# A change to a kernel

A Trainium2 kernel in raw Bass. Each change is traced through the code before it is run; then its result is given, and at the end why.

## The inputs

From the reference program:

~~~python
D_MODEL = 1024
BATCH = 1
SEQ = 512
DEPTH = 4
N_MIXERS = 3
EXPAND = 2
D_INNER = EXPAND * D_MODEL
CONF_KERNEL = 31
SHORT_KERNEL = 3
FOX_HEADS = 16
FOX_HEAD_DIM = D_INNER // FOX_HEADS
Q_BLOCK = 128
NORM_EPS = 1e-6
N_A = (DEPTH + 2) // 3
N_B = (DEPTH + 1) // 3
N_C = DEPTH // 3
DEPTH_2 = 1
HEAD_DIM = 64
N_HEADS_A = 8
N_IDX_HEADS = 8
IDX_DIM = 32
TOPK_TOKENS = 256
N_HEADS_B = 8
N_KV_GROUPS_B = 2
HEADS_PER_GROUP = N_HEADS_B // N_KV_GROUPS_B
CMP_BLOCK = 32
CMP_STRIDE = 16
CMP_HIDDEN = 128
SLC_BLOCK = 64
N_SLC_BLOCKS = 16
WINDOW = 512
FORCED_SCORE = 1.0e4
N_BUCKETS = 32
MAX_DISTANCE = 128
D_FF = 4 * D_MODEL
Q_BLOCK_A = 128
Q_BLOCK_B = 64
EPS = 1e-6
W_QA = N_HEADS_A * HEAD_DIM
W_KA = HEAD_DIM
W_VA = HEAD_DIM
W_QI = N_IDX_HEADS * IDX_DIM
W_KI = IDX_DIM
W_WI = N_IDX_HEADS
W_QB = N_HEADS_B * HEAD_DIM
W_KVB = 6 * N_KV_GROUPS_B * HEAD_DIM
W_GB = 3 * N_HEADS_B
W_GATE = 2 * D_MODEL
_drawn_inputs = setup_inputs
def setup_inputs(seed=0):
    out = dict(first_inputs(seed))
    for name, value in second_inputs(seed + 1).items():
        if name != "x":
            out[name + "_2"] = value
    return out
def setup_inputs(seed=0):
    import zlib
    import numpy as np
    out = dict(_drawn_inputs(seed))
    spreads = {}
    factors = {'a_conv_b': 3.935,
     'a_ln_b': 7.112,
     'b_q_norm': 3.692,
     'b_k_norm': 4.119,
     'norm_mix_2': 5.909,
     'cmp_pe_k_2': 8.0,
     'cmp_pe_v_2': 4.081,
     'norm_mlp_2': 3.504,
     'norm_final_2': 2.719}
    for name, (base, spread) in spreads.items():
        noise = np.random.default_rng([zlib.crc32(name.encode()), seed]).standard_normal(out[name].shape)
        drawn = base * np.exp(spread * noise) if base else spread * noise
        out[name] = __import__('jax').numpy.asarray(drawn.astype(out[name].dtype))
    for name, factor in factors.items():
        out[name] = (out[name] * factor).astype(out[name].dtype)
    return out
~~~

## The kernel

This version passes the check below. Parts that the changes do not touch are left out, as marked.

~~~python
from contextlib import ExitStack
import numpy as np
import concourse.bass as bass
from concourse import mybir
ALU = mybir.AluOpType
ACT = mybir.ActivationFunctionType
F32 = mybir.dt.float32
F32R = mybir.dt.float32r
P = 128
T = 512
NB = T // P
D = 1024
KD = D // P
E = 2048
KE = E // P
EPS = 1e-6
# ... lines 17 to 23 stand in the diff
def flat(waits):
    for w in waits:
        if w is None:
            continue
        if isinstance(w, list):
            yield from flat(w)
        else:
            yield w
class Queue:
    def __init__(self, sem):
        self.sem, self.n, self.ops, self.seen = sem, 0, [], {}
    def wait(self, *waits):
        for sem, value in flat(waits):
            if self.seen.get(sem, 0) < value:
                self.seen[sem] = value
                self.ops.append((None, sem, value))
    def do(self, fn, *waits):
        self.wait(*waits)
        self.n += 1
        self.ops.append((fn, self.sem, 1))
        return (self.sem, self.n)
# ... lines 45 to 47 left out
    def dma(self, out, in_, line, *waits):
        self.wait(*waits)
        line.n += 16
        self.ops.append((lambda e: e.dma_start(out, in_), line.sem, 16))
        return (line.sem, line.n)
    def play(self, eng):
        for fn, sem, value in self.ops:
            if fn is None:
                eng.wait_ge(sem, value)
            elif sem is None:
# ... lines 58 to 60 left out
class Line:
    def __init__(self, sem):
        self.sem, self.n = sem, 0
class Bank:
    def __init__(self, t):
        self.t, self.free = t, []
# ... lines 67 to 70 left out
def build_program(nc, x, a_norm, a_w_in, a_conv_w, a_conv_b, a_ln_g, a_ln_b, a_w_out, b_norm,
# ... lines 72 to 75 left out
    with ctx:
        def sb(name, cols, dt=F32):
            return ctx.enter_context(nc.sbuf_tensor(name, [P, cols], dt))
# ... lines 79 to 82 left out
        X = sb("X", KD * T)
        WR = sb("WR", 2 * 2048)
        HH = sb("HH", 8 * T, F32R)
        HL = sb("HL", 8 * T, F32R)
        WH = sb("WH", 2 * 2048, F32R)
        WL = sb("WL", 2 * 2048, F32R)
        identr = sb("identr", P, F32R)
        causr = sb("causr", P, F32R)
# ... lines 91 to 96 stand in the diff
        SM = sb("SM", 512)
        HT = sb("HT", 2 * T)
        SQ = sb("SQ", 2 * T)
        DG = sb("DG", 2 * T)
        AR = sb("AR", 21500)
        banks = [Bank(ctx.enter_context(nc.psum_tensor(f"ps{i}", [P, T], F32))) for i in range(8)]
# ... lines 103 to 109 left out
        def t3(ap, a):
            return ap.rearrange("p (a b) -> p a b", a=a)
        def xs(k):
            return X[:, k * T:(k + 1) * T]
        def ar(o, n=T):
            return AR[:, o:o + n]
        small_at = [0]
        def small(n):
            if small_at[0] + n > 512:
                small_at[0] = 0
            o = small_at[0]
            small_at[0] += n
            return SM[:, o:o + n]
        def mms(group, *waits):
            pe.wait(*waits)
            for n, (o, l, r, st, sp_) in enumerate(group):
                fn = lambda e, o=o, l=l, r=r, st=st, sp_=sp_: e.matmul(
                    o, l, r, start=st, stop=sp_, skip_group_check=True)
                if n == len(group) - 1:
                    return pe.do(fn)
                pe.quiet(fn)
        def transposes(group, *waits):
            pe.wait(*waits)
            for n, (o, i, idn) in enumerate(group):
                fn = lambda e, o=o, i=i, idn=idn: e.transpose(o, i, idn)
                if n == len(group) - 1:
                    return pe.do(fn)
                pe.quiet(fn)
        def activ(o, i, f, *waits, **kw):
            return act.do(lambda e: e.activation(o, i, f, **kw), *waits)
        def copy_a(o, i, *waits, **kw):
            return activ(o, i, ACT.Copy, *waits, **kw)
        def tt(q, o, a, b, op, *waits):
            return q.do(lambda e: e.tensor_tensor(o, a, b, op), *waits)
        def ts(q, o, a, s1, s2, op0, op1, *waits):
            if op1 is None:
                return q.do(lambda e: e.tensor_scalar(o, a, s1, None, op0), *waits)
            return q.do(lambda e: e.tensor_scalar(o, a, s1, s2, op0, op1), *waits)
        def stt(o, a, s, b, op0, op1, *waits):
            return dve.do(lambda e: e.scalar_tensor_tensor(o, a, s, b, op0, op1), *waits)
        def copy_v(o, i, *waits):
            return dve.do(lambda e: e.tensor_copy(o, i), *waits)
        def copy_p(o, i, *waits):
            return pool.do(lambda e: e.tensor_copy(o, i), *waits)
        specs = []
        def cols(w, *runs):
            specs.append(("in", w, runs))
        def rows(w, k0):
# ... lines 158 to 163 stand in the diff
            for i in range(KE // 2):
                cols(a_w_in[j], (2 * E + 256 * i, 256))
            for k in range(0, KE, 2):
                rows(a_w_out[j], k)
        layer_a_chunks(0)
        cols(b_w_in[0], (4 * E, 16))
# ... lines 170 to 177 stand in the diff
        for i in range(KE):
            cols(c_w_in[0], (2 * E + i * P, P), (i * P, P))
            cols(c_w_in[0], (E + i * P, P), (3 * E + i * P, P))
        for k in range(0, KE, 2):
            rows(c_w_out[0], k)
        layer_a_chunks(1)
        w2in = w_in[0]
        KV = 1448
        cols(w2in, (KV, 256))
        cols(w2in, (640, 256))
        cols(w2in, (512, 64), (512, 64), (896, 32), (896, 32), (896, 32), (896, 32))
        cols(w2in, (KV + 384, 128), (576, 64), (928, 8))
# ... lines 190 to 202 left out
        for i in range(16):
            cols(w_mlp_in[0], (256 * i, 256))
# ... lines 205 to 208 left out
        def halves(kind, tile, i, width):
            t = tile[:, (i % 2) * 2048:(i % 2 + 1) * 2048]
            if kind == "in":
                t = t.rearrange("p (k c) -> p k c", k=8)
                if width <= 128:
                    return [t[:, :, 0:width]]
                return [t[:, :, 0:128], t[:, :, 128:width]]
# ... lines 216 to 221 stand in the diff
                return
            kind, w, what = specs[i]
            c = chunks[i] = Chunk()
            slot = WR[:, (i % 2) * 2048:(i % 2 + 1) * 2048]
            before = chunks[i - 2].taken if i >= 2 else []
            c.width = 256
            if kind == "in":
                dst = slot.rearrange("p (k c) -> p k c", k=8)
                src = w.rearrange("(k p) n -> p k n", p=P)
                o = 0
                for c0, n in what:
                    c.landed = sp.dma(dst[:, :, o:o + n], src[:, :, c0:c0 + n], l_w[i % 2], before)
                    o += n
                c.width = o
            elif kind == "out":
# ... lines 237 to 243 stand in the diff
                return
            c, kind = chunks[i], specs[i][0]
            last = chunks[i - 2].used if i >= 2 else []
            raw = halves(kind, WR, i, c.width)
            c.hi, c.lo = halves(kind, WH, i, c.width), halves(kind, WL, i, c.width)
            c.ready = []
            for r, h, l in zip(raw, c.hi, c.lo):
                a = copy_a(h, r, c.landed, last)
                b = tt(pool, l, r, h, ALU.subtract, a, last)
                c.ready.append([a, b])
            c.taken = [a, b]
            load(i + 2)
        def next_chunk():
            i = at[0]
            at[0] += 1
            if i == 0:
                split(0)
            split(i + 1)
            return chunks[i]
        ready_h = [None] * 8
        def hs(tile, k, sl=slice(0, T)):
            return tile[:, k * T + sl.start:k * T + sl.stop]
        def gemm(c, half, o, *waits):
            group = []
            for k in range(8):
                for n, (w, h) in enumerate(((c.hi, HH), (c.hi, HL), (c.lo, HH))):
                    group.append((o, w[half][:, k, :], hs(h, k), k == 0 and n == 0, k == 7 and n == 2))
            pe.wait(c.ready[half], *waits)
            for k in range(8):
                last = mms(group[3 * k:3 * k + 3], ready_h[k])
            return last
        def gemm_tokens(c, half, tb, o, *waits):
            group = []
            sl = slice(tb * P, (tb + 1) * P)
            for k in range(8):
                for n, (h, w) in enumerate(((HH, c.hi), (HL, c.hi), (HH, c.lo))):
                    group.append((o, hs(h, k, sl), w[half][:, k, :], k == 0 and n == 0, k == 7 and n == 2))
            return mms(group, c.ready[half], ready_h, *waits)
        def rsqrt_small(src, n, scale, use_ln, *waits):
            v, s, y, a, b, c, r = (small(n) for _ in range(7))
            t0 = ts(dve, v, src, scale, EPS, ALU.mult, ALU.add, *waits)
            if use_ln:
                t1 = activ(s, v, ACT.Ln, t0)
                t2 = activ(y, s, ACT.Exp, t1, scale=-0.5)
            else:
                t1 = activ(s, v, ACT.Sqrt, t0)
                t2 = dve.do(lambda e: e.reciprocal(y, s), t1)
            t3_ = tt(dve, a, y, v, ALU.mult, t2)
            t4 = tt(dve, b, a, y, ALU.mult, t3_)
            t5 = ts(dve, c, b, -0.5, 1.5, ALU.mult, ALU.add, t4)
            return r, tt(dve, r, y, c, ALU.mult, t5), t0
        sq_free = [None, None]
        dg_free = [None, None]
        counts = {"sq": 0, "dg": 0, "ht": 0}
        ht_free = [None, None]
        def sq_slot():
            i = counts["sq"] % 2
            counts["sq"] += 1
            return i, SQ[:, i * T:(i + 1) * T]
# ... lines 303 to 316 stand in the diff
        def mean_square(bank):
            for k in range(KD):
                i, sq = sq_slot()
                a = activ(sq, xs(k), ACT.Square, x_ready[k], sq_free[i])
                sq_free[i] = t = column_sums(bank[:, 0:NB], sq, k == 0, k == KD - 1, a, bank.free)
            return rsqrt_small(bank[:, 0:NB], NB, 1.0 / D, False, t)
        def normalise(g):
# ... lines 324 to 330 stand in the diff
                ht = HT[:, i * T:(i + 1) * T]
                m = stt(ht, xs(k), g[:, k:k + 1], bc[:, :], ALU.mult, ALU.mult, b, ht_free[i], x_ready[k])
                a = copy_a(hs(HH, k), ht, m, h_free[0])
                l = tt(dve if k % 2 == 0 else pool, hs(HL, k), ht, hs(HH, k), ALU.subtract, a, m, h_free[0])
                ht_free[i] = [a, l]
                ready_h[k] = [a, l]
            bc.free = [m]
        def project(nk, tile):
            slot_free = [h_free[0]] * 8
            c = None
            for k in range(nk):
                src, made = tile(k)
# ... lines 343 to 347 left out
                for n in range(8):
                    sl = slice(n * P, (n + 1) * P)
                    b = banks[n]
                    t = mms([(b[:, :], c.hi[k % 2][:, sl], hs(HH, s), k == 0, False),
                             (b[:, :], c.hi[k % 2][:, sl], hs(HL, s), False, False),
                             (b[:, :], c.lo[k % 2][:, sl], hs(HH, s), False, k == nk - 1)],
                            c.ready[k % 2], a, l, b.free if k == 0 else None)
                    if k == nk - 1:
                        x_ready[n] = tt(dve, xs(n), xs(n), b[:, :], ALU.add, t)
                        b.free = [x_ready[n]]
                slot_free[s] = t
                c.used = t
# ... lines 360 to 371 stand in the diff
        xin = ar(0, NB * D)
        sA, sB = ar(4096, P), ar(4224, P)
        sC = ar(4352, 8 * P)
        va = {}
        o = 0
# ... lines 377 to 417 left out
        b.free = [v2]
        for j in range(2):
# ... lines 420 to 422 left out
            v3 = copy_v(CW[:, j * 496:(j + 1) * 496], b[:, 0:496], t)
            b.free = [v3]
        vecs = [v1, v2, v3]
        b1, b2 = banks[4], banks[6]
# ... lines 427 to 429 left out
        t1 = copy_v(gd[0:16, 0:T], b1[0:16, :], t)
        t2 = copy_v(gd[0:16, T:NDIST], b2[0:16, 0:P], t)
        b1.free, b2.free = [t1], [t2]
        scratch = nc.dram_tensor("bias_by_distance", (16, NDIST), F32).ap()
        bias_out = pool.dma(scratch, gd[0:16, :], l_b, t2)
        pool.wait(bias_out)
        VQ = sb("VQ", 1)
        bq_t = ts(dve, VQ[:, :], va["q_norm"], P ** -0.5, None, ALU.mult, None, v1)
        def layer_a(j):
            normalise(va["a_norm"][:, 8 * j:8 * j + 8])
            U = [ar(i * UW, UW) for i in range(KE)]
            Z = [ar(KE * UW + i * T) for i in range(KE)]
# ... lines 442 to 478 stand in the diff
                        c0 = stt(b[:, :], tap(k), w(k, i), b[:, :], ALU.mult, ALU.add, c0, pads)
                        yield
# ... lines 481 to 498 stand in the diff
                        next(work[0])
# ... lines 500 to 518 stand in the diff
                for half in range(2):
                    n = 2 * i + half
                    b = banks[n % 4]
# ... lines 522 to 553 stand in the diff
        LP = {}
        lp_free = {}
        def softmax_rows(key, logits, bias, n, at_, made, bank):
            p = LP["tiles"][at_][:, 0:n]
            neg = small(1)
            t = dve.do(lambda e: e.tensor_tensor_reduce(p, logits, bias, -1.0, 3e38, ALU.add, ALU.min, neg),
                       made, lp_free.get(at_))
            bank.free = [t]
            ssum = LP["sums"][key]
            return p, activ(p, p, ACT.Exp, t, scale=-1.0, bias=neg, accum_out=ssum)
        def layer_b():
            normalise(va["b_norm"])
            o = 0
            def take(n):
                nonlocal o
# ... lines 569 to 577 stand in the diff
            KN = [take(T) for _ in range(2)]
            CB = [take(T) for _ in range(2)]
            NEGC = take(T)
            SELH = take(2 * P)
            LF = take(64)
            FB = take(16)
            tri = RAW[0]
            fb = pool.dma(FB, bass.AP(b_f_bias.tensor, 0, [[0, P], [1, 16]]), l_b2, h_free[0])
            g = pool.do(lambda e: e.memset(tri, 1.0), h_free[0])
            tri_ready = pool.do(lambda e: e.affine_select(out=tri[:, 0:P], in_=tri[:, 0:P], compare_op=ALU.is_ge,
                                                          fill=0.0, base=0, pattern=[[1, P]],
                                                          channel_multiplier=-1), g)
            c = next_chunk()
            b = banks[5]
            for tb in range(NB):
                t = gemm_tokens(c, 0, tb, b[:, tb * 16:(tb + 1) * 16], b.free)
            c.used = t
            f, ab, ex, mn = take(64), take(64), take(64), take(64)
            for tb in range(NB):
                t1 = tt(dve, f[:, tb * 16:(tb + 1) * 16], b[:, tb * 16:(tb + 1) * 16], FB, ALU.add, t, fb)
            b.free = [t1]
            t2 = activ(ab, f, ACT.Abs, t1)
            t2 = activ(ex, ab, ACT.Exp, t2, scale=-1.0)
# ... lines 601 to 612 stand in the diff
                for half in range(2):
                    n = 2 * i + half
                    b = banks[n % 4]
                    t = gemm(c, half, b[:, :], b.free)
# ... lines 617 to 642 stand in the diff
                t = gemm(st.c, half, b[:, :], b.free)
                st.c.used = t
                a = copy_a(RAW[half], b[:, :], t, raw_free[half])
                s, sq = sq_slot()
                a2 = activ(sq, b[:, :], ACT.Square, t, sq_free[s])
                b.free = [a2]
                st.raw.append(a)
                st.sq.append((s, sq, a2))
            def statistics(h):
                st = heads[h]
                b = banks[2]
                for half, (s, sq, made) in enumerate(st.sq):
# ... lines 655 to 681 stand in the diff
                st.sums = small(4)
                LP["sums"] = [st.sums[:, i:i + 1] for i in range(4)]
                st.p = []
                for i in range(NB):
                    n = (i + 1) * P
                    b = banks[4 + i % 2]
                    t = mms([(b[:, 0:n], QN[s][:, i * P:(i + 1) * P], KN[s][:, 0:n], True, False),
                             (b[:, i * P:n], identr[:, :], causr[:, :], False, True)], st.q, st.k, consts, b.free)
                    st.p.append(softmax_rows(i, b[:, 0:n], CB[s][:, 0:n], n, i, [t, st.cb], b))
                qn_free[s] = kn_free[s] = t
                cb_free[s] = b.free
                st.rinv = small(4)
# ... lines 694 to 748 stand in the diff
            project(KE, lambda i: (Z[i], z_ready[i]))
        def layer_c():
            normalise(va["c_norm"])
            Y = [ar(i * T) for i in range(KE)]
            o = KE * T
            cs = [ar(o + i * T) for i in range(2)]
            zs = [ar(o + (2 + i) * T) for i in range(2)]
            cu = [ar(o + 4 * T + i * (T + 2), T + 2) for i in range(2)]
            pads = [pool.do(lambda e, i=i: e.memset(cu[i][:, 0:2], 0.0), h_free[0]) for i in range(2)]
            w = lambda k, i: va["c_conv"][:, k * 16 + i:k * 16 + i + 1]
            done = [None] * KE
            for i in range(KE):
# ... lines 761 to 763 left out
                b0, b1, b2, b3 = banks[4 * s:4 * s + 4]
                t0 = gemm(c, 0, b0[:, :], b0.free)
# ... lines 766 to 783 left out
        def second():
            normalise(va["norm_mix"])
            o = 0
            def take(n):
                nonlocal o
                o += n
                return ar(o - n, n)
# ... lines 791 to 812 left out
            base = o
            PT = take(1280)
            LP["tiles"] = [take((i % 4 + 1) * P) for i in range(8)]
# ... lines 816 to 825 left out
            off = [0, 128, 384, 768]
            done1 = [h_free[0], x_ready]
            def table_load(h0, *waits):
                src = bass.AP(scratch.tensor, h0 * NDIST, [[1, P], [NDIST, 8], [1, T]])
                return pool.dma(t3(B, 8), src, l_b, bias_out, *waits)
            b_ready = table_load(8, done1)
            def hidden_in(w1, pe_, ln, *waits):
                src = w1[0].rearrange("(l d) n -> d l n", d=64)
                w3 = W1.rearrange("p (l n) -> p l n", l=32)
                pool.dma(w3[0:64, :, :], src, ln, *waits)
# ... lines 836 to 842 left out
            t0 = gemm(c, 0, banks[0][:, :], banks[0].free)
# ... lines 844 to 850 left out
            def compress(src, src_ready, w_ready, dst):
# ... lines 852 to 865 left out
                for g in range(2):
                    sl = slice(64 * g, 64 * g + 64)
# ... lines 868 to 914 left out
            bv = b[:, 0:288].rearrange("p (b c) -> p b c", b=NB)
# ... lines 916 to 968 left out
            def pump(n):
                while n > 0 and work:
                    try:
                        next(work[0])
                        n -= 1
                    except StopIteration:
                        work.pop(0)
# ... lines 976 to 1080 left out
                def turn(i):
                    n = (i + 1) * P
                    b = banks[6 + i % 2]
                    t = transposes([(b[:, k * P:(k + 1) * P], u.p[i][0][:, k * P:(k + 1) * P], ident[:, :])
                                    for k in range(i + 1)], u.pn[i], b.free)
                    lp_free[u.at + i] = t
                    e = copy_a(PT[:, off[i]:off[i] + n], b[:, 0:n], t, pt_free[0])
                    b.free = [e]
                    ev.append(e)
                def pv(i):
                    ot = u.o[u.row:u.row + 64, i * P:(i + 1) * P]
                    group = []
                    if u.compressed:
                        r = 32 * (u.h % 4)
                        g = u.h // 4
                        group.append((ot, CV[r:r + 32, g * 64:(g + 1) * 64],
                                      PCT[r:r + 32, g * T + i * P:g * T + (i + 1) * P], i == 0, False))
                    for k in range(i + 1):
                        group.append((ot, u.v(k), PT[:, off[i] + k * P:off[i] + (k + 1) * P],
                                      u.first and i == 0 and k == 0 and not u.compressed, k == i))
                    return mms(group, ev[i], u.v_ready, cv, pct_ready, u.o.free if u.first else None)
# ... lines 1102 to 1268 left out
def kernel(**inputs):
# ... lines 1270 to 1273 left out
    for name in _INS:
        a = np.ascontiguousarray(inputs[name])
        arrays[f"in_{name}"] = a
        args.append(nc.dram_tensor(f"in_{name}", a.shape, mybir.dt.from_np(a.dtype), kind="ExternalInput").ap())
    onehot = np.zeros((33, NDIST), np.float32)
    ends = BUCKET_AT[1:] + [NDIST]
    for n, (first, end) in enumerate(zip(BUCKET_AT, ends)):
# ... lines 1281 to 1283 left out
    args.append(nc.dram_tensor("in_onehot", onehot.shape, mybir.dt.float32, kind="ExternalInput").ap())
    args.append(nc.dram_tensor("out_y", (1, T, D), mybir.dt.float32, kind="ExternalOutput").ap())
# ... lines 1286 to 1288 left out
~~~

## The check

Each version is built for the chip and then run in the instruction-level simulator with its race detector on. The run must end, and the outputs must be finite and agree with the reference within bounds. A version can fail by a data race, a semaphore race, a deadlock, NaN or inf, wrong values, a read of memory that it has not written, or a refusal by the build. The simulator fills memory that was never written with NaN and refuses most reads of bytes that still belong to an earlier tile. The race detector takes semaphore waits and drains, with what follows from them, as order. Queue order serves between TensorE's matmuls and transposes, except in the row-tile case below; on another engine it does not order a compute instruction's write after an earlier compute instruction's read, whatever the distance. It also counts as data races, when nothing orders them, two engines on one PSUM bank and 32-partition quadrant, reads included; two matmuls from different row tiles of one tiling mode into one bank and quadrant; and two Pool instructions in which different Q7 cores both read or both write the same 16 partitions, the cores being counted from each operand's start partition. A wait on an engine's compute instruction covers its earlier compute instructions. Most reads of SBUF or PSUM bytes last written under another tensor's name are refused, padding included.

## Change 1, to the kernel above

~~~diff
--- before.py
+++ after.py
@@ -17,7 +17,7 @@
 NEG = -1e30
 TAPS = 31
 PAD = TAPS - 1
-POOL_TAPS = 4
+POOL_TAPS = 6
 UW = T + PAD
 BUCKET_AT = list(range(17)) + [19, 21, 24, 27, 31, 35, 40, 46, 52, 59, 67, 77, 87, 99, 113]
 NDIST = T + P
@@ -91,6 +91,8 @@
         MR = sb("MR", 1280, F32R)
         ident = sb("ident", P)
         ones = sb("ones", P)
+        centre = sb("centre", P)
+        ST = sb("ST", 208)
         VA = sb("VA", 112)
         VB = sb("VB", 96)
         CW = sb("CW", 2 * 496)
@@ -158,6 +160,8 @@
             specs.append(("out", w, k0))
         def wide(w, c0):
             specs.append(("wide", w, c0))
+        def deep(w, c0, k0):
+            specs.append(("deep", w, (c0, k0)))
         def layer_a_chunks(j):
             for i in range(KE):
                 cols(a_w_in[j], (i * P, P), (E + i * P, P))
@@ -170,8 +174,9 @@
         for i in range(KE // 2):
             cols(b_w_in[0], (3 * E + 256 * i, 256))
         for h in range(16):
-            if h % 2 == 0:
-                cols(b_w_in[0], (2 * E + h * P, 256))
+            if h % 4 == 0:
+                deep(b_w_in[0], 2 * E + h * P, 0)
+                deep(b_w_in[0], 2 * E + h * P, 4)
             cols(b_w_in[0], (h * P, P), (E + h * P, P))
         for k in range(0, KE, 2):
             rows(b_w_out[0], k)
@@ -216,6 +221,8 @@
             t = t.rearrange("p (k c) -> p k c", k=2 if kind == "out" else 4)
             if kind == "out":
                 return [t[:, 0, :], t[:, 1, :]]
+            if kind == "deep":
+                return [t[:, 0:2, :], t[:, 2:4, :]]
             return [t[:, :, 0:256], t[:, :, 256:512]]
         def load(i):
             if i >= len(specs):
@@ -237,7 +244,8 @@
                 src = w.rearrange("(k p) n -> p k n", p=P)[:, what:what + 2, :]
                 c.landed = sp.dma(slot.rearrange("p (k c) -> p k c", k=2), src, l_w[i % 2], before)
             else:
-                src = w.rearrange("(k p) n -> p k n", p=P)[:, :, what:what + 512]
+                c0, k0 = what if kind == "deep" else (what, 0)
+                src = w.rearrange("(k p) n -> p k n", p=P)[:, k0:k0 + 4, c0:c0 + 512]
                 c.landed = sp.dma(slot.rearrange("p (k c) -> p k c", k=4), src, l_w[i % 2], before)
         def split(i):
             if i >= len(specs):
@@ -303,14 +311,16 @@
         def column_sums(o, tile, first, last, *waits):
             return mms([(o[:, tb:tb + 1], tile[:, tb * P:(tb + 1) * P], ones[:, 0:1], first and tb == 0, last)
                         for tb in range(NB)], *waits)
-        def spread(col, o, ready, *waits):
+        def diagonal(col, ready):
             i = counts["dg"] % 2
             counts["dg"] += 1
             dg = DG[:, i * T:(i + 1) * T]
-            for tb in range(NB):
-                t = ts(dve, dg[:, tb * P:(tb + 1) * P], ident[:, :], col[:, tb:tb + 1], None, ALU.mult, None,
-                       ready, dg_free[i])
-            dg_free[i] = mms([(o, ones[:, :], dg, True, True)], t, *waits)
+            made = tt(dve, t3(dg, NB), ident[:, :].unsqueeze(1).broadcast_to([P, NB, P]),
+                      col.unsqueeze(2).broadcast_to([P, NB, P]), ALU.mult, ready, dg_free[i])
+            return i, dg, made
+        def spread(diag, o, *waits):
+            i, dg, made = diag
+            dg_free[i] = mms([(o, ones[:, :], dg, True, True)], made, *waits)
             return dg_free[i]
         x_ready = [None] * KD
         h_free = [None]
@@ -324,7 +334,7 @@
             st, bc = banks[6], banks[7]
             r, t, read = mean_square(st)
             st.free = [read]
-            b = spread(r, bc[:, :], t, bc.free)
+            b = spread(diagonal(r, t), bc[:, :], bc.free)
             for k in range(KD):
                 i = counts["ht"] % 2
                 counts["ht"] += 1
@@ -360,12 +370,15 @@
             h_free[0] = t
         g0 = pool.do(lambda e: e.memset(ident[:, :], 0.0))
         pool.do(lambda e: e.memset(ones[:, :], 1.0))
+        gc = pool.do(lambda e: e.memset(centre[:, :], -1.0 / P))
         SM0 = HT[:, 0:P]
         g0 = pool.do(lambda e: e.memset(SM0, 0.0))
         g1 = pool.do(lambda e: e.affine_select(out=ident[:, :], in_=ident[:, :], compare_op=ALU.not_equal, fill=1.0,
                                                base=0, pattern=[[-1, P]], channel_multiplier=1), g0)
         g2 = pool.do(lambda e: e.affine_select(out=SM0, in_=SM0, compare_op=ALU.is_ge, fill=NEG,
                                                base=0, pattern=[[-1, P]], channel_multiplier=1), g0)
+        pool.do(lambda e: e.affine_select(out=centre[:, :], in_=centre[:, :], compare_op=ALU.not_equal,
+                                          fill=1.0 - 1.0 / P, base=0, pattern=[[-1, P]], channel_multiplier=1), gc)
         g3 = copy_p(identr[:, :], ident[:, :], g1)
         consts = copy_p(causr[:, :], SM0, g2)
         ht_free[0] = consts
@@ -442,37 +455,54 @@
             o = KE * (UW + T)
             sig = [ar(o + i * T) for i in range(2)]
             acc1 = [ar(o + (2 + i) * T) for i in range(2)]
-            prod = [ar(o + (4 + i) * T) for i in range(2)]
-            pacc = ar(o + 6 * T)
+            prod = [ar(o + (4 + i) * T) for i in range(3)]
+            pacc = [ar(o + (7 + i) * T) for i in range(2)]
             w = lambda k, i: CW[:, j * 496 + k * 16 + i:j * 496 + k * 16 + i + 1]
             vec = lambda name, i: vb[name][:, 16 * j + i:16 * j + i + 1]
             pads = pool.do(lambda e: e.memset(AR[:, 0:KE * UW].rearrange("p (i u) -> p i u", i=KE)[:, :, 0:PAD], 0.0),
                            h_free[0], x_ready)
             sig_free = [None, None]
             acc1_free = [None, None]
-            state = {"pacc": None, "prod": [None, None], "np": 0, "sum": None}
+            pacc_free = [None, None]
+            prod_free = [None] * 3
+            n_prod = [0]
             conv_done = [None] * KE
             u_ready = [None] * KE
-            sums = banks[6]
+            sums, centred = banks[6], banks[7]
+            class Side:
+                def __init__(self, i):
+                    self.i, self.k, self.c0 = i, 0, None
+                def step(self):
+                    i = self.i
+                    u, b, pa = U[i], banks[4 + i % 2], pacc[i % 2]
+                    if self.k == 0:
+                        self.c0 = activ(b[:, :], u[:, PAD:], ACT.Identity, u_ready[i], vecs, b.free,
+                                        scale=w(PAD, i), bias=vec("conv_b", i))
+                        self.q = ts(pool, pa, u[:, 0:T], w(0, i), None, ALU.mult, None, u_ready[i], pads,
+                                    pacc_free[i % 2])
+                    elif self.k < POOL_TAPS:
+                        n = n_prod[0] % 3
+                        n_prod[0] += 1
+                        a = copy_a(prod[n], u[:, self.k:self.k + T], prod_free[n], pads, scale=w(self.k, i))
+                        prod_free[n] = self.q = tt(pool, pa, pa, prod[n], ALU.add, a, self.q)
+                    self.k += 1
+                def finish(self):
+                    while self.k < POOL_TAPS:
+                        self.step()
+            sides = {}
             def conv(i):
                 u = U[i]
                 tap = lambda k: u[:, k:k + T]
                 b = banks[4 + i % 2]
                 s1 = acc1[i % 2]
-                c0 = activ(b[:, :], tap(PAD), ACT.Identity, u_ready[i], vecs, b.free,
-                           scale=w(PAD, i), bias=vec("conv_b", i))
-                q = ts(pool, pacc, tap(0), w(0, i), None, ALU.mult, None, u_ready[i], pads, state["pacc"])
-                for k in range(1, POOL_TAPS):
-                    n = state["np"] % 2
-                    state["np"] += 1
-                    a = copy_a(prod[n], tap(k), state["prod"][n], pads, scale=w(k, i))
-                    q = tt(pool, pacc, pacc, prod[n], ALU.add, a, q)
-                    state["prod"][n] = q
-                yield
+                if i not in sides:
+                    sides[i] = Side(i)
+                sides[i].finish()
+                c0 = sides[i].c0
                 mid = (POOL_TAPS + PAD) // 2
                 ks0 = list(range(mid, PAD))
                 ks1 = list(range(POOL_TAPS, mid))
-                c1 = None
+                c1, n = None, 0
                 while ks0 or ks1:
                     if ks0:
                         k = ks0.pop(0)
@@ -481,18 +511,24 @@
                     if ks1:
                         k = ks1.pop(0)
                         if c1 is None:
-                            c1 = stt(s1, tap(k), w(k, i), pacc, ALU.mult, ALU.add, q, acc1_free[i % 2])
-                            state["pacc"] = c1
+                            c1 = stt(s1, tap(k), w(k, i), pacc[i % 2], ALU.mult, ALU.add, sides[i].q,
+                                     acc1_free[i % 2], pads)
+                            pacc_free[i % 2] = c1
                         else:
                             c1 = stt(s1, tap(k), w(k, i), s1, ALU.mult, ALU.add, c1)
                         yield
+                    n += 1
+                    if n > 1 and n % 2 == 0 and i + 1 < KE and u_ready[i + 1] is not None:
+                        if i + 1 not in sides:
+                            sides[i + 1] = Side(i + 1)
+                        sides[i + 1].step()
                 m = tt(dve, u[:, PAD:], b[:, :], s1, ALU.add, c0, c1)
                 b.free = [m]
                 acc1_free[i % 2] = m
                 conv_done[i] = m
-                state["sum"] = column_sums(sums[:, 0:NB], u[:, PAD:], i == 0, i == KE - 1, m, sums.free)
                 yield
             work = []
+            stats = {"n": 0, "last": None}
             def pump(n):
                 while n > 0 and work:
                     try:
@@ -500,19 +536,43 @@
                         n -= 1
                     except StopIteration:
                         work.pop(0)
+            def statistics(behind):
+                while stats["n"] < KE - behind and conv_done[min(stats["n"] + behind, KE - 1)] is not None:
+                    i = stats["n"]
+                    stats["n"] += 1
+                    u = U[i][:, PAD:]
+                    first = sums.free if i == 0 else None
+                    mms([(sums[:, 4 * i + tb:4 * i + tb + 1], u[:, tb * P:(tb + 1) * P], ones[:, 0:1],
+                          i == 0 and tb == 0, True) for tb in range(NB)], conv_done[i], first)
+                    t = mms([(centred[:, :], centre[:, :], u, True, True)], centred.free)
+                    s, sq = sq_slot()
+                    a = activ(sq, centred[:, :], ACT.Square, t, sq_free[s])
+                    centred.free = [a]
+                    if stats["last"] is not None:
+                        squares()
+                    stats["last"] = (i, s, sq, a)
+                if stats["n"] == KE and stats["last"] is not None:
+                    squares()
+            def squares():
+                i, s, sq, a = stats["last"]
+                stats["last"] = None
+                sq_free[s] = stats["sum"] = mms(
+                    [(sums[:, 64 + tb:65 + tb], sq[:, tb * P:(tb + 1) * P], ones[:, 0:1], False, i == KE - 1)
+                     for tb in range(NB)], a)
             for i in range(KE):
                 c = next_chunk()
                 bv, bg = banks[2 * (i % 2)], banks[2 * (i % 2) + 1]
-                tv = gemm(c, 0, bv[:, :], bv.free)
                 tg = gemm(c, 1, bg[:, :], bg.free)
-                c.used = tg
                 s = activ(sig[i % 2], bg[:, :], ACT.Sigmoid, tg, sig_free[i % 2])
                 bg.free = [s]
+                tv = gemm(c, 0, bv[:, :], bv.free)
+                c.used = tv
                 u_ready[i] = tt(dve, U[i][:, PAD:], bv[:, :], sig[i % 2], ALU.mult, tv, s)
                 bv.free = [u_ready[i]]
                 sig_free[i % 2] = u_ready[i]
+                statistics(2)
                 work.append(conv(i))
-                pump(17)
+                pump(16)
             z_ready = [None] * KE
             for i in range(KE // 2):
                 c = next_chunk()
@@ -522,32 +582,40 @@
                     t = gemm(c, half, b[:, :], b.free)
                     z_ready[n] = activ(Z[n], b[:, :], ACT.Silu, t)
                     b.free = [z_ready[n]]
+                    statistics(2)
                     pump(9)
                 c.used = t
             h_free[0] = t
             pump(10 ** 6)
-            mu, rs = small(NB), None
-            m = ts(dve, mu, sums[:, 0:NB], 1.0 / E, None, ALU.mult, None, state["sum"])
-            sums.free = [m]
-            bc = banks[7]
-            mb = spread(mu, bc[:, :], m, bc.free)
-            d_ready = [None] * KE
-            for i in range(KE):
-                u = U[i][:, PAD:]
-                d_ready[i] = tt(dve, u, u, bc[:, :], ALU.subtract, mb, state["sum"])
-                s, sq = sq_slot()
-                a = activ(sq, u, ACT.Square, d_ready[i], sq_free[s])
-                sq_free[s] = t = column_sums(sums[:, 0:NB], sq, i == 0, i == KE - 1, a, sums.free)
-            bc.free = [d_ready[KE - 1]]
-            r, t, read = rsqrt_small(sums[:, 0:NB], NB, 1.0 / E, False, t)
-            sums.free = [read]
-            t = spread(r, bc[:, :], t, bc.free)
-            rb = sig[0]
-            rb_ready = copy_a(rb, bc[:, :], t, sig_free[0])
-            bc.free = [rb_ready]
+            statistics(0)
+            mu = ST[:, 0:4]
+            dev, var, d2 = ST[:, 8:72], ST[:, 4:8], ST[:, 72:136]
+            mr = ST[:, 136:140]
+            own = ST[:, 140:204]
+            q = ts(dve, own, sums[:, 0:64], 1.0 / P, None, ALU.mult, None, stats["sum"])
+            q = dve.do(lambda e: e.tensor_reduce(mu, own.rearrange("p (i b) -> p b i", b=NB), mybir.AxisListType.X,
+                                                 ALU.add), q)
+            qm = ts(dve, mu, mu, 1.0 / KE, None, ALU.mult, None, q)
+            q = tt(dve, t3(dev, KE), t3(own, KE), mu.unsqueeze(1).broadcast_to([P, KE, NB]), ALU.subtract, qm)
+            q = tt(dve, d2, dev, dev, ALU.mult, q)
+            q = dve.do(lambda e: e.tensor_reduce(var, d2.rearrange("p (i b) -> p b i", b=NB), mybir.AxisListType.X,
+                                                 ALU.add), q)
+            q = stt(var, var, float(P), sums[:, 64:68], ALU.mult, ALU.add, q)
+            sums.free = [q]
+            r, t, read = rsqrt_small(var, NB, 1.0 / E, False, q)
+            b0, b1 = banks[0], banks[1]
+            q = tt(dve, mr, mu, r, ALU.mult, t, qm)
+            t0 = spread(diagonal(r, t), b0[:, :], b0.free)
+            t1 = spread(diagonal(mr, q), b1[:, :], b1.free)
+            rb, mb = sig[0], sig[1]
+            rb_ready = copy_a(rb, b0[:, :], t0, sig_free[0])
+            b0.free = [rb_ready]
+            mb_ready = copy_a(mb, b1[:, :], t1, sig_free[1])
+            b1.free = [mb_ready]
             def tile(i):
                 u = U[i][:, PAD:]
-                t = tt(dve, u, u, rb, ALU.mult, rb_ready, d_ready[i])
+                t = tt(dve, u, u, rb, ALU.mult, rb_ready, stats["sum"])
+                t = tt(dve, u, u, mb, ALU.subtract, mb_ready, t)
                 t = activ(u, u, ACT.Silu, t, scale=vec("ln_g", i), bias=vec("ln_b", i))
                 return u, tt(dve, u, u, Z[i], ALU.mult, t, z_ready[i])
             project(KE, tile)
@@ -569,9 +637,9 @@
                 o += n
                 return ar(o - n, n)
             Z = [take(T) for _ in range(KE)]
-            V = [take(NB * 256) for _ in range(2)]
+            V = [take(NB * T) for _ in range(2)]
             PT = [take(1280) for _ in range(2)]
-            LP["tiles"] = [take(T) for _ in range(5)]
+            LP["tiles"] = [take((i + 1) * P) for i in range(NB)]
             lp_free.clear()
             RAW = [take(T) for _ in range(2)]
             QN = [take(T) for _ in range(2)]
@@ -601,12 +669,7 @@
             t2 = activ(ab, ex, ACT.Ln, t2, bias=1.0)
             t3_ = ts(dve, mn, f, 0.0, None, ALU.min, None, t1)
             t4 = tt(dve, LF, mn, ab, ALU.subtract, t2, t3_)
-            b = banks[6]
-            t = mms([(b[0:16, tb * P:T], LF[:, tb * 16:(tb + 1) * 16], tri[:, 0:T - tb * P], tb == 0, tb == NB - 1)
-                     for tb in range(NB)], t4, tri_ready, b.free)
-            negc = copy_a(NEGC[0:16, :], b[0:16, :], t, scale=-1.0)
-            b.free = [negc]
-            raw_free = [t, None]
+            raw_free = [None, None]
             z_ready = [None] * KE
             for i in range(KE // 2):
                 c = next_chunk()
@@ -617,26 +680,38 @@
                     z_ready[n] = activ(Z[n], b[:, :], ACT.Silu, t)
                     b.free = [z_ready[n]]
                 c.used = t
+                if i == 1:
+                    b = banks[6]
+                    t = mms([(b[0:16, tb * P:T], LF[:, tb * 16:(tb + 1) * 16], tri[:, 0:T - tb * P],
+                              tb == 0, tb == NB - 1) for tb in range(NB)], t4, tri_ready, b.free)
+                    negc = copy_a(NEGC[0:16, :], b[0:16, :], t, scale=-1.0)
+                    b.free = [negc]
+                    raw_free[0] = t
             v_ready, v_free = [None, None], [None, None]
             qn_free, kn_free = [None, None], [None, None]
             cb_free, sel_free = [None, None], [None, None]
             pt_free = [None, None]
             heads = {}
             def values(h):
-                c = next_chunk()
-                s = (h // 2) % 2
-                v3 = V[s].rearrange("p (b c) -> p b c", b=NB)
-                done = []
-                for half in range(2):
-                    b = banks[half]
+                s = (h // 4) % 2
+                for part_ in range(2):
+                    c = next_chunk()
                     for tb in range(NB):
-                        t = gemm_tokens(c, half, tb, b[:, tb * P:(tb + 1) * P], b.free)
-                    e = copy_a(v3[:, :, half * P:(half + 1) * P], b[:, :].rearrange("p (b c) -> p b c", b=NB),
-                               t, v_free[s])
-                    b.free = [e]
-                    done.append(e)
-                c.used = t
-                v_ready[s] = done
+                        b = banks[tb]
+                        sl = slice(tb * P, (tb + 1) * P)
+                        group = []
+                        for kk in range(4):
+                            k = 4 * part_ + kk
+                            wh, wl = c.hi[kk // 2][:, kk % 2, :], c.lo[kk // 2][:, kk % 2, :]
+                            for n, (x_, w_) in enumerate(((HH, wh), (HH, wl), (HL, wh))):
+                                group.append((b[:, :], hs(x_, k, sl), w_, k == 0 and n == 0, k == 7 and n == 2))
+                        t = mms(group, c.ready, ready_h, b.free)
+                        if part_ == 1:
+                            e = (copy_v if tb % 2 else copy_a)(V[s][:, tb * T:(tb + 1) * T], b[:, :], t, v_free[s])
+                            b.free = [e]
+                            done = v_ready[s] if tb else []
+                            v_ready[s] = done + [e]
+                    c.used = t
             def part(h, half):
                 st = heads[h]
                 b = banks[half]
@@ -655,27 +730,30 @@
                     t = mms([(b[:, half * 4 + tb:half * 4 + tb + 1], sq[:, tb * P:(tb + 1) * P], ones[:, 0:1],
                               half == 0 and tb == 0, True) for tb in range(NB)], made, b.free)
                     sq_free[s] = t
-                st.rs, st.rs_ready, read = rsqrt_small(b[:, 0:8], 8, 1.0 / P, True, t)
+                rs, t, read = rsqrt_small(b[:, 0:8], 8, 1.0 / P, True, t)
                 b.free = [read]
+                st.dq = diagonal(rs[:, 0:4], t)
+                st.dk = diagonal(rs[:, 4:8], t)
+                sel = SELH[0:16, (h % 2) * P:(h % 2 + 1) * P]
+                st.sel = copy_v(sel, ident[0:16, h:h + 1].broadcast_to([16, P]), sel_free[h % 2])
             def normal(h):
                 st = heads[h]
                 s = h % 2
+                b = banks[3]
+                sel = SELH[0:16, s * P:(s + 1) * P]
+                sel_free[s] = t = mms([(b[:, :], sel, NEGC[0:16, :], True, True)], st.sel, negc, b.free)
+                st.cb = copy_a(CB[s], b[:, :], t, cb_free[s])
+                b.free = [st.cb]
                 b = banks[2]
-                t = spread(st.rs[:, 0:4], b[:, :], st.rs_ready, b.free)
+                t = spread(st.dq, b[:, :], b.free)
                 st.q = stt(QN[s], RAW[0], VQ[:, 0:1], b[:, :], ALU.mult, ALU.mult, t, st.raw[0], bq_t, qn_free[s])
                 b.free = [st.q]
                 raw_free[0] = st.q
                 b = banks[7]
-                t = spread(st.rs[:, 4:8], b[:, :], st.rs_ready, b.free)
+                t = spread(st.dk, b[:, :], b.free)
                 st.k = stt(KN[s], RAW[1], va["k_norm"], b[:, :], ALU.mult, ALU.mult, t, st.raw[1], kn_free[s])
                 b.free = [st.k]
                 raw_free[1] = st.k
-                sel = SELH[0:16, s * P:(s + 1) * P]
-                se = copy_v(sel, ident[0:16, h:h + 1].broadcast_to([16, P]), sel_free[s])
-                b = banks[2]
-                sel_free[s] = t = mms([(b[:, :], sel, NEGC[0:16, :], True, True)], se, negc, b.free)
-                st.cb = copy_a(CB[s], b[:, :], t, cb_free[s])
-                b.free = [st.cb]
             def scores(h):
                 st = heads[h]
                 s = h % 2
@@ -694,55 +772,56 @@
                 r = dve.do(lambda e: e.reciprocal(st.rinv, st.sums), [x[1] for x in st.p])
                 st.pn = [ts(pool, p, p, st.rinv[:, i:i + 1], None, ALU.mult, None, r)
                          for i, (p, _) in enumerate(st.p)]
-            def weigh(h):
+            off = [0, 128, 384, 768]
+            def turn(h, i):
                 st = heads[h]
-                s, vs_ = h % 2, (h // 2) % 2
-                v3 = V[vs_].rearrange("p (b c) -> p b c", b=NB)
+                s = h % 2
+                n = (i + 1) * P
+                b = banks[6 + i % 2]
+                t = transposes([(b[:, k * P:(k + 1) * P], st.p[i][0][:, k * P:(k + 1) * P], ident[:, :])
+                                for k in range(i + 1)], st.pn[i], b.free)
+                lp_free[i] = t
+                dst = PT[s][:, off[i]:off[i] + n]
+                e = (copy_v if i % 2 else copy_a)(dst, b[:, 0:n], t, pt_free[s])
+                b.free = [e]
+                st.ev.append(e)
+            def weigh(h, i):
+                st = heads[h]
+                s, vs_ = h % 2, (h // 4) % 2
                 ob = banks[3]
-                ev = []
-                off = [0, 128, 384, 768]
-                def turn(i):
-                    n = (i + 1) * P
-                    b = banks[6 + i % 2]
-                    t = transposes([(b[:, k * P:(k + 1) * P], st.p[i][0][:, k * P:(k + 1) * P], ident[:, :])
-                                    for k in range(i + 1)], st.pn[i], b.free)
-                    lp_free[i] = t
-                    dst = PT[s][:, off[i]:off[i] + n]
-                    e = (copy_v if i % 2 else copy_a)(dst, b[:, 0:n], t, pt_free[s])
-                    b.free = [e]
-                    ev.append(e)
-                def pv(i):
-                    return mms([(ob[:, i * P:(i + 1) * P], v3[:, k, (h % 2) * P:(h % 2 + 1) * P],
-                                 PT[s][:, off[i] + k * P:off[i] + (k + 1) * P], i == 0 and k == 0, k == i)
-                                for k in range(i + 1)], ev[i], v_ready[vs_], ob.free)
-                turn(0)
-                turn(1)
-                pv(0)
-                turn(2)
-                pv(1)
-                turn(3)
-                pv(2)
-                t = pv(3)
-                pt_free[s] = v_free[vs_] = t
-                z_ready[h] = tt(dve, Z[h], ob[:, :], Z[h], ALU.mult, t, z_ready[h])
-                ob.free = [z_ready[h]]
+                o_ = (h % 4) * P
+                t = mms([(ob[:, i * P:(i + 1) * P], V[vs_][:, k * T + o_:k * T + o_ + P],
+                          PT[s][:, off[i] + k * P:off[i] + (k + 1) * P], i == 0 and k == 0, k == i)
+                         for k in range(i + 1)], st.ev[i], v_ready[vs_], ob.free)
+                if i == 3:
+                    pt_free[s] = v_free[vs_] = t
+                    z_ready[h] = tt(dve, Z[h], ob[:, :], Z[h], ALU.mult, t, z_ready[h])
+                    ob.free = [z_ready[h]]
             for h in range(18):
                 if h < 16:
-                    if h % 2 == 0:
+                    if h % 4 == 0:
                         values(h)
                     st = heads[h] = Chunk()
-                    st.raw, st.sq = [], []
+                    st.raw, st.sq, st.ev = [], [], []
                     st.c = next_chunk()
+                    part(h, 0)
                 if 1 <= h <= 16:
                     normal(h - 1)
-                if h < 16:
-                    part(h, 0)
                 if h >= 2:
-                    weigh(h - 2)
+                    turn(h - 2, 0)
+                    turn(h - 2, 1)
                 if h < 16:
                     part(h, 1)
+                if h >= 2:
+                    turn(h - 2, 2)
+                    weigh(h - 2, 0)
+                    turn(h - 2, 3)
+                    weigh(h - 2, 1)
+                    weigh(h - 2, 2)
                 if 1 <= h <= 16:
                     scores(h - 1)
+                if h >= 2:
+                    weigh(h - 2, 3)
                 if h < 16:
                     statistics(h)
             h_free[0] = heads[15].c.used
~~~

### Trace

1. Hunks in order.
 - POOL_TAPS goes from 4 to 6.
 - New SBUF tensors `centre` (512 B) and `ST` (832 B).
 - New chunk kind "deep": 4 k-rows by 512 columns in specs, halves and load.
 - Layer B values come as two deep chunks per four heads.
 - `spread` is split into `diagonal` (one broadcast tensor_tensor into DG) and the matmul.
 - `normalise` follows that split, and Pool builds `centre`.
 - Layer A: `prod` ring of 3, two `pacc`, class Side, gate gemm before value gemm, `statistics`/`squares` on banks 6 and 7, new variance arithmetic in ST, new `tile`.
 - Layer B: larger V, smaller LP tiles, the NEGC matmul moved to gate trip i == 1, `values` over banks 0-3, diagonals and selector built in `statistics`, CB moved to bank 3, `turn`/`weigh` split, the head loop reordered.

2. Space. Bytes per partition: X, WR, HH, HL, WH, WL 98304; identr and causr 1024; MR 5120; ident, ones, centre 1536; ST 832; VA 448; VB 384; CW 3968; SM 2048; HT, SQ, DG 12288; AR 86000. The total is 211952 against about 208 KiB, the usable size the Trainium skill's SBUF page gives. VQ adds a small column; lines 79-82 and 103-109 are left out, so the sum is not proven complete. Within AR, layer A needs 16*(542+512) + 9*512 = 21472 of 21500. Layer B needs 8192+4096+2560+1280+1024+1024+1024+1024+512+256+64+16+256 = 21328. Both fit.

3. Deep chunks. `src[:, k0:k0 + 4, c0:c0 + 512]` fills 4*512 = 2048 columns, one WR slot. `halves` returns rows 0:2 and 2:4; `c.hi[kk // 2][:, kk % 2, :]` picks row kk. For h = 0, 4, 8, 12 the specs hold deep, deep, then the q/k chunk, and the loop takes them in that order. `c.used = t` is set per part before the next `next_chunk`, so split(i+1) finds it. Part 0 starts each of banks 0-3 at k = 0 and part 1 ends at k = 7, with no other user between them. This agrees.

4. `diagonal` has two DG slots; can a slot be refilled before its matmul is issued? In layer B, `statistics(h)` fills two slots, and `normal(h)` spreads both before `statistics(h+1)`. `dg_free` is then set, and the next fill waits on it. In layer A each diagonal is spread, with alternating slots. Closed.

5. `centre`. Its memset ticket gc is waited by its affine_select, which precedes `consts` on Pool. PE reaches it through ready_h, whose makers followed `ht_free[0] = consts`. The diagonal is 1 - 1/P and the rest -1/P, symmetric, so the matmul subtracts each channel block's mean.

6. Side. With POOL_TAPS 6, mid = 18, ks0 = 18..29 and ks1 = 6..17, twelve each. Side steps fall at n = 2, 4, 6, 8, 10, 12, six steps for k = 0..5, and `finish` covers the rest. Side(i) overwrites pacc[i % 2] after `pacc_free`, set in conv(i-2), which ended before conv(i-1) began. Bank 4 + i % 2 waits `b.free` from the same conv. A prod slot waits the Pool add that read it. The final in-place write of u waits c0 and c1, and c1 waited the last Pool add, which waited the ACT copies. Closed.

7. Statistics of layer A. Only i == 0, tb == 0 starts bank 6; columns 4i+tb (0..63) and 64..67 have clear bits, so the first write to each overwrites and later squares add. This is the start-on-first-only idiom of the Trainium skill's PSUM page. Bank 7 is rewritten only after `centred.free = [a]`. Squares run one trip late, yet slot i-2 is freed during trip i-1. The DVE read of bank 6 waits `stats["sum"]`, the last PE square. Variance is centred squares plus 128 times the squared block-mean deviations, over E. `tile` subtracts mu*r after scaling by r. The arithmetic holds, and every ST step waits its predecessor.

8. NEGC at i == 1. `raw_free[0] = t` is set after the matmul that reads tri = RAW[0], before any head. `negc` is made before `normal` uses it. Closed.

9. Bank 3 in the head loop. `values` uses it with free e; `normal` waits that and frees it by st.cb; `weigh(.,0)` waits `ob.free`; `weigh(.,3)` frees it by z_ready. `scores` uses banks 4 and 5, `turn` 6 and 7, `part` 0 and 1. No overlap. `st.ev[i]` exists before each weigh. LP tiles hold exactly (i+1)*128 columns.

10. RAW in the head loop. RAW has two tiles indexed by half only: `RAW = [take(T) for _ in range(2)]`, and `part` does `a = copy_a(RAW[half], b[:, :], t, raw_free[half])`. The removed order was `normal(h - 1)` and then `part(h, 0)`. The new order puts `part(h, 0)` right after `st.c = next_chunk()`, ahead of `normal(h - 1)`. Does `raw_free[0]` still protect the previous head's q?
 - h = 0: part(0,0) waits the tri matmul and fills RAW[0] with q of head 0; part(0,1) fills RAW[1]; statistics(0).
 - h = 1: part(1,0) waits `raw_free[0]`, still the tri matmul's ticket, since normal(0) has not been issued. ACT writes q of head 1 into RAW[0]. Afterwards normal(0) issues `stt(QN[s], RAW[0], VQ[:, 0:1], b[:, :], ...)` on DVE, waiting t, `st.raw[0]`, bq_t and qn_free.
 - Middle trip h = 7: raw_free[0] is the q ticket of head 5, while head 6's q is still unread.
 - Last trip h = 15: the same, with head 14.

11. Can another wait order the two at h = 1? `st.raw[0]` is head 0's earlier ACT ticket. t is the PE spread, which waits `made` on DVE and bank 2's free, the DVE `read` in statistics(0). PE's preceding selector matmul waits st.sel (DVE), negc (an earlier ACT ticket) and bank 3's free, from values(0) before part(1,0). PE did issue head 1's gemm before the spread, but that orders the gemm, not the ACT copy following it. No chain runs from the RAW[0] copy of head 1 to the DVE read, nor back. The engines are independent processors needing a semaphore between them, as the Trainium skill's architecture page states. The half = 1 copy still follows normal(h - 1) and is ordered.

12. Weighing. All other places traced close, subject to the left-out lines. The RAW[0] write by ACT in part(h, 0) against the DVE read in normal(h - 1) is unordered from h = 1 on, for every schedule; had the copy landed first, head h - 1 would also take head h's query. The race is met first, wrong values second. The forecast is a data race on RAW[0] in layer B.

Verdict before the run: it fails with a data race (chance of passing: 3 in 100).

### Result

The version failed with a data race.

~~~text
RaceCondition: Single-core race (core 0)
READ(AR) without proper synchronization with prior op WRITE(AR) which is Activation instruction #355, but this READ is only synchronized with Activation instructions through #352.
Prior Instruction I-19434 : ACT Activation wait:S[s_pe]>=759 out=[dt.float32@AR_set+16128:[[21500, 128], [1, 512]]] in=[dt.float32@ps0_set:[[512, 128], [1, 512]], 0, 1, 0] func=ActivationFunctionType.Copy  update:S[s_act]++1
Current Instruction I-15703 : DVE TensorScalarPtr wait:S[s_pe]>=761 out=[dt.float32@AR_set+17152:[[21500, 128], [1, 512]]] in=[dt.float32@AR_set+16128:[[21500, 128], [1, 512]], dt.float32@VQ_set:[[1, 128], [1, 1]], dt.float32@ps2_set:[[512, 128], [1, 512]]] op0=AluOpType.mult reverse0=False op1=AluOpType.mult reverse1=False apply_transpose=False is_tensor_scalar_addr=False is_scalar_tensor_tensor=True is_tensor_tensor_scan=False negate_second_output=False  update:S[s_dve]++1
~~~

## Trying a fix

Steps 10 and 11 found this fault. The ACT write to AR+16128, instruction #355, is `copy_a(RAW[half], ...)` for the next head; the DVE read through VQ is `normal(h - 1)`, synchronised only through #352. Issuing `part(h, 0)` after it makes `raw_free[0]` current.

~~~diff
--- before.py
+++ after.py
@@ -805,7 +805,8 @@
                     st.raw, st.sq, st.ev = [], [], []
                     st.c = next_chunk()
-                    part(h, 0)
                 if 1 <= h <= 16:
                     normal(h - 1)
+                if h < 16:
+                    part(h, 0)
                 if h >= 2:
                     turn(h - 2, 0)
~~~

`normal(h - 1)` now sets `raw_free[0]` to `st.q` before `part(h, 0)` takes it, so the copy into RAW[0] waits for the DVE read and the earlier query survives. No space is added, and every wait still names an instruction issued earlier. RAW[1] already had this order. Later heads, layer C and the second layer A have not been cleared by the failed run, so a hidden race or a wrong value remains possible, though a pass is likely. Chance of passing: 88 in 100.

The patched version passed the check.

The run confirms that the new order closes the race and that no later fault shows in the simulator; the patched version was not run on a chip. The patch cures the fault. It gives up one part of the change, the first gemm of a head issued ahead of the previous head's `normal`. Issuing only the query half of `normal(h - 1)` before `part(h, 0)` would be another place to mend.

## Why change 1 failed

The rule is in the code: `raw_free[half]` protects RAW only if the previous head's reader has stored its ticket before the next `copy_a(RAW[half], ...)` is issued. Before the change, `normal(h - 1)` came first, and `raw_free[0] = st.q` ordered the copy behind the read.

A chip would be exposed too: as step 11 notes, engines are ordered only through semaphores.

The trace in hindsight. The forecast of a data race was right, and steps 10 and 11 decided it: the first found the stale ticket, the second searched for any other wait that could stand in for it. The sums recount: 211952 bytes in step 2, 21472 and 21328 columns for AR, and twelve taps in each list of step 6. Step 2 rested on left-out lines for the space total; the build reached the simulator, which settles that doubt. The patched version keeps the layer A statistics, the deep chunks and the bank use, so the pass shows no fault in these in the simulator. The wrong values of step 12 were not reported separately.

To carry over. When a software pipeline is reordered and a buffer's free ticket lives in a variable, check that the previous reader is issued, and its ticket stored, before the next writer takes it, unless another wait orders the two. Check each half or slot separately, because here only half 0 moved ahead of its reader.
